# A change to a kernel

A Trainium2 kernel in Tile for eight cores. Each change is traced through the code before it is run; then its result is given, and at the end why.

## The inputs

From the reference program:

~~~python
D_MODEL = 1024
BATCH = 1
SEQ = 512
DEPTH = 1
D_MIX = D_MODEL
D_HGRN = D_MIX // 2
HGRN_HEAD_DIM = 128
HGRN_HEADS = D_HGRN // HGRN_HEAD_DIM
HGRN_CHUNK = 64
D_ATTN = D_MIX - D_HGRN
ATTN_HEAD_DIM = 64
ATTN_HEADS = D_ATTN // ATTN_HEAD_DIM
DILATED_PATTERNS = ((128, 1), (512, 4), (2048, 16))
D_IN_PROJ = 4 * D_HGRN + 3 * D_ATTN
N_EXPERTS = 32
TOP_K = 4
D_EXPERT = D_MODEL
SWIGLU_ALPHA = 1.702
SWIGLU_LIMIT = 7.0
MOE_BLOCK = 128
NORM_EPS = 1e-6
kernel_name = 'hymba_hgrn2_dilated_moe_block'
_drawn_inputs = setup_float32
def setup_float32(seed: int = 0) -> dict:
    key = jax.random.key(0)
    ks = jax.random.split(key, 16)
    f32 = jnp.float32
    nrm = lambda k, shape, scale: jax.random.normal(k, shape, f32) * scale
    return {
        'x': jax.random.normal(ks[0], (BATCH, SEQ, D_MODEL), f32),
        'norm1_g': 1.0 + nrm(ks[1], (DEPTH, D_MODEL), 0.02),
        'w_in': nrm(ks[2], (DEPTH, D_MODEL, D_IN_PROJ), D_MODEL ** -0.5),
        'hgrn_lb_logits': nrm(ks[3], (DEPTH + 1, D_HGRN), 0.5),
        'hgrn_norm_g': 1.0 + nrm(ks[4], (DEPTH, D_HGRN), 0.02),
        'attn_norm_g': 1.0 + nrm(ks[5], (DEPTH, D_ATTN), 0.02),
        'w_out': nrm(ks[6], (DEPTH, D_MIX, D_MODEL), D_MIX ** -0.5),
        'norm2_g': 1.0 + nrm(ks[7], (DEPTH, D_MODEL), 0.02),
        'router_w': nrm(ks[8], (DEPTH, D_MODEL, N_EXPERTS), D_MODEL ** -0.5),
        'router_b': nrm(ks[9], (DEPTH, N_EXPERTS), 0.01),
        'w_up': nrm(ks[10], (DEPTH, N_EXPERTS, D_MODEL, 2 * D_EXPERT), D_MODEL ** -0.5),
        'b_up': nrm(ks[11], (DEPTH, N_EXPERTS, 2 * D_EXPERT), 0.01),
        'w_down': nrm(ks[12], (DEPTH, N_EXPERTS, D_EXPERT, D_MODEL), D_EXPERT ** -0.5),
        'b_down': nrm(ks[13], (DEPTH, N_EXPERTS, D_MODEL), 0.01),
        'final_norm_g': 1.0 + nrm(ks[14], (D_MODEL,), 0.02),
    }
def setup_float32(seed=0):
    import zlib
    import numpy as np
    out = dict(_drawn_inputs(seed))
    spreads = {}
    factors = {'hgrn_norm_g': 3.163, 'b_up': 8.0, 'b_down': 8.0, 'final_norm_g': 2.872}
    for name, (base, spread) in spreads.items():
        noise = np.random.default_rng([zlib.crc32(name.encode()), seed]).standard_normal(out[name].shape)
        drawn = base * np.exp(spread * noise) if base else spread * noise
        out[name] = __import__('jax').numpy.asarray(drawn.astype(out[name].dtype))
    for name, factor in factors.items():
        out[name] = (out[name] * factor).astype(out[name].dtype)
    return out
def setup_inputs():
    return {k: jnp.asarray(v).astype(jnp.bfloat16) for k, v in setup_float32(0).items()}
~~~

## The kernel

This version passes the check below. Parts that the changes do not touch are left out, as marked.

~~~python
import numpy as np
import ml_dtypes
import concourse.bass as bass
import concourse.tile as tile
from concourse import mybir
from concourse.libnrt import PhysicalAddress, get_dma_mask_from_physical, logical_to_physical_core_id
F32 = mybir.dt.float32
BF16 = mybir.dt.bfloat16
F16 = mybir.dt.float16
U8 = mybir.dt.uint8
I32 = mybir.dt.int32
ALU = mybir.AluOpType
ACTF = mybir.ActivationFunctionType
AX = mybir.AxisListType
NP_BF16 = ml_dtypes.bfloat16
EPS = 1e-6
CAP = 128
LOG_FLOOR = float(np.exp(-10.0))
P = 128
GROUPS = [list(range(8))]
LANES = 8
def to_rank0(arm):
    phys = logical_to_physical_core_id(arm.logical - arm.logical % 8, arm.node_id_4)
    mask = get_dma_mask_from_physical(arm.pa.phys, phys)
    lanes = [1 << b for b in range(16) if mask >> b & 1][:LANES]
    assert len(lanes) == LANES
    pa = PhysicalAddress.from_phys(phys)
    return {"pid": pa.pnc, "routing_id": pa.rid, "dma_engine_mask": sum(lanes)}
def input_shard_spec():
    s8 = ("core_a", "core_b", "hbm")
    return {
        "w_up": (None, s8, None, None),
        "b_up": (None, s8, None),
        "w_down": (None, s8, None, None),
    }
def _consts():
    q = np.arange(P)[:, None]
    k = np.arange(P)[None, :]
    def mult(off):
        d = q - k + off
        c = ((d >= 0) & (d <= 128)).astype(np.uint8)
        c += (d >= 0) & (d % 4 == 0)
        c += (d >= 0) & (d % 16 == 0)
        return c
    codes = np.concatenate([mult(256), mult(128), mult(0)], axis=1)
    ustrict = (q < k).astype(NP_BF16)
    iota1 = np.tile(np.where(np.arange(P) < CAP, np.arange(1, P + 1), -9984)[None, :], (P, 1)).astype(NP_BF16)
    ident = np.eye(P).astype(NP_BF16)
    return np.concatenate([ident, ustrict, iota1], axis=1), codes
def kernel(tc, ins, outs):
    nc = tc.nc
    out = outs[0]
    V, S, G, T, SP = nc.vector, nc.scalar, nc.gpsimd, nc.tensor, nc.sync
    cb_np, cc_np = _consts()
    cb_d = nc.inline_tensor(cb_np, name="cb")
    cc_d = nc.inline_tensor(cc_np, name="cc")
    x_d = ins["x"][0]
    w_in_d = ins["w_in"][0]
    pid = nc.partition_id()
    import contextlib
    with contextlib.ExitStack() as es, nc.allow_non_contiguous_dma("small strided loads"), nc.allow_low_precision("16-bit pipeline"):
        wpool = es.enter_context(tc.sbuf_pool(name="wexp", bufs=2))
        cpool = es.enter_context(tc.sbuf_pool(name="const", bufs=1))
        ppool = es.enter_context(tc.psum_pool(name="psum", bufs=1))
        wox = contextlib.ExitStack()
        wopool = wox.enter_context(tc.sbuf_pool(name="wo", bufs=1, side="right"))
        mix = contextlib.ExitStack()
        def ps(tag, shape, dt=F32, bufs=2):
            return ppool.tile(shape, dt, name=tag, tag=tag, bufs=bufs)
        S.preload_act_table_set("natural_log_exp_and_others")
        zw = cpool.tile([P, 128], BF16, name="zw")
        V.memset(zw[:], 0.0)
        cb = cpool.tile([P, 384], BF16, name="cbt")
        ident = cb[:, 0:128]
        ustrict = cb[:, 128:256]
        iota1 = cb[:, 256:384]
        onesb = cpool.tile([P, P], BF16, name="onesb")
        ones = onesb[:]
        V.memset(ones, 1.0)
        sel = cpool.tile([P, 4, 64], BF16, name="sel")
        identf = cpool.tile([P, P], F32, name="identf")
        identh = cpool.tile([P, P], F16, name="identh")
        xrT = cpool.tile([P, 8, 64], BF16, name="xrT")
        grow = cpool.tile([16, P], BF16, name="grow")
        gcol = cpool.tile([P, 16], F32, name="gcol")
        gcatf = gcol[:, 0:8]
        g2f = gcol[:, 8:16]
        rw = cpool.tile([P, 8, 32], BF16, name="rw")
        rwf = cpool.tile([P, 8, 32], F32, name="rwf")
        rbb = cpool.tile([64, 32], BF16, name="rbb")
        bdn = cpool.tile([32, 1024], BF16, name="bdn")
        bur = cpool.tile([32, 256], BF16, name="bur")
        bu = cpool.tile([P, 2, 32], F32, name="bu")
        x1 = cpool.tile([64, 1024], F32, name="x1")
        eps = cpool.tile([P, 1], F32, name="eps")
        mhalf = cpool.tile([P, 1], F32, name="mhalf")
        V.memset(eps[:], EPS)
        G.memset(mhalf[:], -0.5)
        def rsqrt_act(o, i, tmp):
            S.activation(tmp, i, ACTF.Ln, bias=eps[0 : i.shape[0], :])
            return S.activation(o, tmp, ACTF.Exp, scale=-0.5)
        def rsqrt(o, i):
            G.tensor_scalar(o, i, EPS, None, ALU.add)
            G.tensor_tensor(o, o, mhalf[0 : o.shape[0], :], ALU.pow)
        mpool = mix.enter_context(tc.sbuf_pool(name="mix", bufs=1))
        xt = mpool.tile([P, 4, 1024], BF16, name="xt")
        w_in = mpool.tile([P, 8, 576], BF16, name="w_in")
        w_inh = w_in[:].bitcast(F16)
        cf = mpool.tile([P, 512], F32, name="cft")
        cu = mpool.tile([P, 512], U8, name="cut")
        codes = mpool.tile([P, 384], U8, name="codes")
        g1 = mpool.tile([8, P], BF16, name="g1")
        lbl = mpool.tile([P, 2], BF16, name="lbl")
        w_out = wopool.tile([P, 8, 1024], BF16, name="w_out")
        S.dma_start(out=cb[:, 0:128], in_=cb_d[:, 0:128])
        S.dma_start(out=g1[:], in_=ins["norm1_g"][0].rearrange("(k p) -> k p", p=P))
        for c in range(4):
            SP.dma_start(out=xt[:, c, :], in_=x_d[c * 128 : (c + 1) * 128, :])
        head = pid // 2
        offs = [(512 + head * 128, 0, 128), (head * 128, 128, 128), (2048 + pid * 64, 256, 64), (2560 + pid * 64, 320, 64),
                (1024 + pid * 64, 384, 64), (3072 + pid * 64, 448, 64), (1536 + pid * 64, 512, 64)]
        w_in_v = w_in_d.rearrange("(k p) c -> p k c", p=P)
        for off, o, n in offs:
            SP.dma_start(out=w_in[:, :, o : o + n], in_=w_in_v[:, :, bass.ds(off, n)])
        G.dma_start(out=lbl[:], in_=ins["hgrn_lb_logits"][:, :].rearrange("l c -> c l")[bass.ds(head * 128, 128), :])
        G.dma_start(out=codes[:], in_=cc_d[:, :])
        G.dma_start(out=grow[0:4, :], in_=ins["hgrn_norm_g"][0].rearrange("(k p) -> k p", p=P))
        G.dma_start(out=grow[4:8, :], in_=ins["attn_norm_g"][0].rearrange("(k p) -> k p", p=P))
        G.dma_start(out=grow[8:16, :], in_=ins["norm2_g"][0].rearrange("(k p) -> k p", p=P))
        G.dma_start(out=cb[:, 128:384], in_=cb_d[:, 128:384])
        wov = ins["w_out"][0].rearrange("(k p) c -> p k c", p=P)
        for k in range(0, 8, 4):
            SP.dma_start(out=w_out[:, k : k + 4, :], in_=wov[:, k : k + 4, :])
# ... lines 134 to 138 left out
        def alloc_expert(pu, pd_):
            wu.append(pu.tile([P, 8, 8, 256], BF16, name="wu", tag="wu"))
            wd.append(pd_.tile([P, 8, 1024], BF16, name="wd", tag="wd"))
# ... lines 142 to 145 left out
        def wdma(o, i):
            one = SP.dma_start(out=o, in_=i)
            if len(wq) >= 3:
                tc.add_manual_dep(one.ins, wq[-3].ins.name, sync_dep, reason="weight stream depth")
            if wq:
                tc.add_manual_dep(one.ins, wq[-1].ins.name, order_dep, reason="weight stream order")
            for n, after in gates:
                if len(wq) == n:
                    tc.add_manual_dep(one.ins, after.ins.name, sync_dep, reason="exchange first")
            wq.append(one)
        def load_up(e):
            uv = ins["w_up"][0, e].rearrange("(k p) c -> p k c", p=P)
            for j in range(8):
                for k in (0, 4) if (e, j) == (1, 3) else (0,):
                    n = 4 if (e, j) == (1, 3) else 8
                    wdma(wu[e][:, j, k : k + n, :], uv[:, k : k + n, j * 256 : (j + 1) * 256])
        def load_down(e):
            dv = ins["w_down"][0, e].rearrange("(k p) c -> p k c", p=P)
            for k, n in ((0, 2), (2, 1), (3, 1), (4, 2), (6, 2)) if e == 0 else ((0, 2), (2, 2), (4, 2), (6, 2)):
                wdma(wd[e][:, k : k + n, :], dv[:, k : k + n, :])
        def load_expert(e):
            load_up(e)
            load_down(e)
        def warm(n, after=None):
            pw = ps("mm", [P, 512], bufs=4)
            with contextlib.ExitStack() as st:
                if after is not None:
                    st.enter_context(tc.issue_after(after.ins))
                for _ in range(n):
                    one = T.matmul(pw[:], zw[:], zw[:].unsqueeze(1).broadcast_to([P, 4, 128]), start=True, stop=True)
            return one
        ssq = mpool.tile([P, 4], F32, name="ssq")
        r1 = mpool.tile([P, 4], F32, name="r1")
        lnt = mpool.tile([P, 4], F32, name="lnt")
        junk = mpool.tile([P, 1024], BF16, name="junk")
        g1f = mpool.tile([P, 8], F32, name="g1f")
        onesf = mpool.tile([P, P], F32, name="onesf")
        xT = mpool.tile([P, 8, 512], BF16, name="xT")
# ... lines 184 to 186 left out
        pt = ps("tp", [P, 1024], BF16)
# ... lines 188 to 197 left out
        rsqrt_act(r1[:], ssq[:], lnt[:])
        def scale_w(eng, o, n):
            eng.tensor_tensor(w_inh[:, :, o : o + n], w_in[:, :, o : o + n], g1f[:].unsqueeze(2).broadcast_to([P, 8, n]), ALU.mult)
        G.tensor_tensor(w_inh[:, 0:4, 0:128], w_in[:, 0:4, 0:128], g1f[:, 0:4].unsqueeze(2).broadcast_to([P, 4, 128]), ALU.mult)
# ... lines 202 to 204 left out
        scale_w(G, 384, 192)
        def proj(o):
            p_ = ps("mm", [P, 512], bufs=4)
            for k in range(8):
                T.matmul(p_[:], w_inh[:, k, o : o + 128], xT[:, k, :], start=k == 0, stop=k == 7)
            return p_
        lb = mpool.tile([P, 4], F32, name="lb")
        G.tensor_tensor(lb[:, 3:4], lbl[:, 1:2], lbl[:, 0:1], ALU.subtract)
# ... lines 213 to 217 left out
        lbf = mpool.tile([P, 1], F32, name="lbf")
# ... lines 219 to 221 left out
        for c in range(4):
            dg = mpool.tile([P, P], F32, name="dg", tag="dg", bufs=2)
            V.tensor_scalar(dg[:], identf[:], r1[:, c : c + 1], None, ALU.mult)
            T.matmul(prb[:, c * 128 : (c + 1) * 128], onesf[:], dg[:], start=True, stop=True)
        rB = mpool.tile([P, 512], F32, name="rB")
        S.copy(rB[:], prb[:])
        sig = mpool.tile([P, 512], F32, name="sig")
        lf = mpool.tile([P, 512], F32, name="lf")
        bb = mpool.tile([P, 512], F32, name="bb")
# ... lines 231 to 236 left out
        ksb = mpool.tile([P, 512], F16, name="ksb")
        G.tensor_scalar(ksb[:], sig[:], lb[:, 2:3], lb[:, 1:2], ALU.mult, ALU.add)
        pq = proj(128)
        qsb = mpool.tile([P, 512], F16, name="qsb")
# ... lines 241 to 243 left out
        aq = mpool.tile([64, 512], F16, name="aq")
        ak = mpool.tile([64, 512], F16, name="ak")
        dd = mpool.tile([P, 512], F32, name="dd", tag="dd0")
# ... lines 247 to 251 left out
        vav = mpool.tile([P, 4, 128], F16, name="vav")
        gr = mpool.tile([P, 4, 64], F32, name="gr")
        sg = mpool.tile([P, 4, 64], F32, name="sg")
        for c2 in range(2):
            p_ = ps("mm", [P, 2, 256], bufs=4)
            for c in range(2):
                for k in range(8):
                    t0 = (c2 * 2 + c) * 128
                    T.matmul(p_[:, c, 0:192], xT[:, k, t0 : t0 + 128], w_inh[:, k, 384:576], start=k == 0, stop=k == 7)
            rb2 = r1[:, c2 * 2 : c2 * 2 + 2].unsqueeze(2)
            for c in range(2):
                with tc.issue_after(lf0.ins):
                    S.activation(vav[:, c2 * 2 + c, :], p_[:, c, 0:128], ACTF.Copy, scale=r1[:, c2 * 2 + c : c2 * 2 + c + 1])
            with tc.issue_after(dd16.ins):
                V.tensor_tensor(gr[:, c2 * 2 : c2 * 2 + 2, :], p_[:, :, 128:192], rb2.broadcast_to([P, 2, 64]), ALU.mult)
        S.activation(sg[:], gr[:], ACTF.Exp, scale=-1.0)
        S.activation(sg[:], sg[:], ACTF.Ln, bias=onesf[:, 0:1])
# ... lines 269 to 271 left out
        rq = mpool.tile([P, 4], F32, name="rq")
        G.tensor_scalar(rq[:], r1[:], 128.0**-0.5, None, ALU.mult)
        lnm = mpool.tile([P, 512], F32, name="lnm")
# ... lines 275 to 284 left out
        mx = mpool.tile([P, 4], F32, name="mx")
        rs = mpool.tile([P, 4], F32, name="rs")
        pao = ps("y", [P, 512])
        def attend(i):
            n = (i + 1) * 128
            pS = ps("mm", [P, 512], bufs=4)
            T.matmul(pS[:, 0:n], aq[:, i * 128 : (i + 1) * 128], ak[:, 0:n], start=True, stop=True)
            sb_ = mpool.tile([P, 512], F32, name="sS", tag="sS", bufs=2)
            V.tensor_tensor_reduce(sb_[:, 0:n], pS[:, 0:n], cf[:, 512 - n : 512], -0.125, 1e30, ALU.add, ALU.min, mx[:, i : i + 1])
            pb = mpool.tile([P, 512], F16, name="pb", tag="pb", bufs=2)
# ... lines 295 to 298 left out
            pbT = mpool.tile([P, 512], F16, name="pbT", tag="pbT", bufs=2)
# ... lines 300 to 302 left out
        eq = mpool.tile([P, 512], F32, name="eq")
        ek = mpool.tile([P, 512], F32, name="ek")
# ... lines 305 to 309 left out
        nb = mpool.tile([P, 1], F32, name="nb")
        for B in (256, 128, 64, 32, 16):
            n = 512 // (2 * B)
            dd = mpool.tile([P, 512], F32, name="dd", tag="dd", bufs=2)
            pp = mpool.tile([P, 512], F16, name=f"pp{B}")
# ... lines 315 to 321 left out
            else:
                E = G if B in (32, 16) else V
# ... lines 324 to 331 left out
        pay = mpool.tile([P, 4, 132], F16, name="pay")
        V.reciprocal(rs[:], rs[:])
        rs8 = mpool.tile([P, 4], F32, name="rs8")
        V.tensor_scalar(rs8[:], rs[:], 0.125, None, ALU.mult)
        sa = mpool.tile([P, 4], F32, name="sa")
# ... lines 337 to 342 left out
        G.tensor_copy(xrT[:].rearrange("p k (t j) -> p k t j", t=4), xT_own)
        pd = ps("mm", [P, 512], bufs=4)
        po1 = ps("mm", [P, 512], bufs=4)
        po2 = ps("mm", [P, 512], bufs=4)
        for c in range(2):
            T.matmul(po1[:, c * 256 : (c + 1) * 256], lv[256][:, c * 128 : (c + 1) * 128], lv[256][:, 256:512], start=True, stop=True)
        T.matmul(po2[:, 0:128], lv[128][:, 0:128], lv[128][:, 128:256], start=True, stop=True)
        T.matmul(po2[:, 128:256], lv[128][:, 256:384], lv[128][:, 384:512], start=True, stop=True)
        for c in range(4):
            T.matmul(pd[:, c * 128 : (c + 1) * 128], ek[:, c * 128 : (c + 1) * 128], eq[:, c * 128 : (c + 1) * 128], start=True, stop=True)
        for B in (64, 32, 16):
            for g in range(512 // (2 * B)):
                s0 = g * 2 * B
                c, r = s0 // 128, s0 % 128
                T.matmul(pd[r : r + B, s0 + B : s0 + 2 * B], lv[B][:, s0 : s0 + B], lv[B][:, s0 + B : s0 + 2 * B], start=True, stop=True)
        Ad = mpool.tile([P, 512], F16, name="Ad")
        A1 = mpool.tile([P, 512], F16, name="A1")
        A2 = mpool.tile([P, 256], F16, name="A2")
# ... lines 361 to 365 left out
        rss = mpool.tile([P, 4], F32, name="rss")
# ... lines 367 to 381 left out
        pt = ps("tp", [P, 1024], BF16)
# ... lines 383 to 386 left out
        orx = cpool.tile([64, 8, 132], F16, name="orx")
# ... lines 388 to 393 left out
        wu.append(epool.tile([P, 8, 8, 256], BF16, name="wu2"))
        mpool = epool
        G.tensor_tensor(rwf[:], rw[:], g2f.unsqueeze(2).broadcast_to([P, 8, 32]), ALU.mult)
        rh = cpool.tile([64, 4], F32, name="rh")
        rl = cpool.tile([64, 4], F32, name="rl")
# ... lines 399 to 401 left out
        on = epool.tile([64, 512], F16, name="on", tag="tt")
        for h in range(4):
            V.tensor_scalar(on[:, h * 128 : (h + 1) * 128].rearrange("p (t v) -> p t v", t=2), orx[:, 2 * h : 2 * h + 2, 0:64], rh[:, h : h + 1], None, ALU.mult)
        onT = epool.tile([P, 8, 64], F16, name="onT")
        oa = epool.tile([64, 512], F16, name="oa", tag="sgm")
# ... lines 407 to 412 left out
        s2 = cpool.tile([64, 4], F32, name="s2")
        x1T = epool.tile([P, 8, 64], F32, name="x1T", tag="x1T")
        x1h = epool.tile([P, 8, 64], F16, name="x1h")
        x1q = epool.tile([P, 8, 64], BF16, name="x1q", tag="x1q")
        pl = ps("y", [P, 512])
        pss = ps("y", [P, 512])
        pt = ps("tp", [64, 1024], F16)
        for g in range(2):
            py = ps("mm", [P, 512], bufs=4)
            for m in range(4):
                for i, k in enumerate((4, 5, 6, 7, 0, 1, 2, 3)):
                    T.matmul(py[:, m * 64 : (m + 1) * 64], w_out[:, k, (g * 4 + m) * 128 : (g * 4 + m + 1) * 128], onT[:, k, :], start=i == 0, stop=i == 7)
            ks = slice(g * 4, g * 4 + 4)
            V.tensor_tensor(x1T[:, ks, :], py[:, 0:256].rearrange("p (k t) -> p k t", k=4), xrT[:, ks, :], ALU.add)
            S.activation(x1q[:, ks, :], x1T[:, ks, :], ACTF.Square)
            V.tensor_tensor(x1h[:, ks, :], x1T[:, ks, :], g2f[:, ks].unsqueeze(2).broadcast_to([P, 4, 64]), ALU.mult)
# ... lines 429 to 437 left out
        hall = [epool.tile([P, 4, 512], F16, name=f"hall{i}") for i in range(2)]
        h2p = [epool.tile([64, 512], F16, name=f"h2p{i}") for i in range(2)]
        V.tensor_scalar(h2p[0][:], pt[:, 0:512], s2[:, 2:3], None, ALU.mult)
        S.activation(h2p[1][:], pt[:, 512:1024], ACTF.Copy, scale=s2[:, 2:3])
        gall = epool.tile([P, 4, 32], F16, name="gall")
        with tc.collective(replica_groups=GROUPS, shared_outs=[hall[0][:], gall[:], hall[1][:]], sems=3) as cc_:
# ... lines 444 to 446 left out
            lg = epool.tile([64, 32], F32, name="lg")
            V.scalar_tensor_tensor(lg[:], pl[0:64, 0:32], s2[:, 2:3], rbb[:], ALU.mult, ALU.add)
            t8 = cpool.tile([64, 8], F32, name="t8")
            V.max(t8[:], lg[:])
            nm = cpool.tile([64, 4], F32, name="nm")
            V.tensor_scalar(nm[:, 0:1], t8[:, 0:1], -1.0, None, ALU.mult)
            ex = epool.tile([64, 32], F32, name="ex")
            ex_done = S.activation(ex[:], lg[:], ACTF.Exp, bias=nm[:, 0:1])
            gt = epool.tile([64, 32], F32, name="gt")
            V.scalar_tensor_tensor(gt[:], lg[:], t8[:, 3:4], ex[:], ALU.is_ge, ALU.mult, accum_out=nm[:, 1:2])
            V.reciprocal(nm[:, 2:3], nm[:, 1:2])
            gth = cpool.tile([64, 32], F16, name="gth")
# ... lines 459 to 466 left out
        wd.append(rpool.tile([P, 8, 1024], BF16, name="wd2"))
# ... lines 468 to 472 left out
        gbT = mpool.tile([32, 64], F16, name="gbT")
        pt = ps("tp", [P, 512], F16)
        T.transpose(pt[0:32, 0:64], gth[:], identh[0:64, 0:64])
        V.tensor_copy(gbT[:], pt[0:32, 0:64])
        for hf in range(2):
            py = ps("mm", [P, 512], bufs=4)
            with tc.issue_after(last_r.ins):
                for k in range(4):
                    T.matmul(py[0:64, k * 128 : (k + 1) * 128], x1T[:, hf * 4 + k, :], identf[:], start=k == 0, stop=False)
            T.matmul(py[0:64, :], gbT[:], bdn[:, hf * 512 : (hf + 1) * 512], start=False, stop=True)
            with tc.issue_after(ex_done.ins):
                S.copy(x1[:, hf * 512 : (hf + 1) * 512], py[0:64, :])
        pt = ps("tp", [P, 512], BF16)
        for pr_ in range(2):
            T.transpose(pt[:, pr_ * 32 : pr_ * 32 + 32], bur[:].rearrange("p (j t) -> p t j", t=2)[:, pr_, :], ident[0:32, 0:32])
        V.tensor_copy(bu[:], pt[:, 0:64].rearrange("p (t m) -> p t m", t=2))
        big = wpool.tile([P, 8, 4, 512], BF16, name="big", tag="wu")
        fgb = epool.tile([P, 256], BF16, name="fgb")
        def load_fgb(hf):
            one = SP.dma_start(out=fgb[hf * 32 : (hf + 1) * 32, :], in_=ins["final_norm_g"][hf * 256 : (hf + 1) * 256].unsqueeze(0).broadcast_to([32, 256]))
            tc.add_manual_dep(one.ins, wq[-1].ins.name, order_dep, reason="after the weight stream")
        x1hl = x1[:].bitcast(BF16).rearrange("p (d i) -> p i d", i=2)
        G.tensor_tensor(x1hl[:, 0, :], x1[:], x1hl[:, 1, :], ALU.subtract)
        s16 = epool.tile([P, 16], BF16, name="s16")
# ... lines 497 to 500 left out
        fold = epool.tile([P, P], F32, name="fold")
# ... lines 502 to 506 left out
        mk = epool.tile([P, 4, 4], BF16, name="mk")
# ... lines 508 to 512 left out
        for c in range(4):
            for d in range(c):
                T.matmul(pp_[:, c * 4 : c * 4 + 4], ones, mk[:, d, :], start=d == 0, stop=False)
            T.matmul(pp_[:, c * 4 : c * 4 + 4], ustrict, mk[:, c, :], start=c == 0, stop=True)
        cnt = epool.tile([P, 5], I32, name="cnt")
        V.tensor_scalar(cnt[:, 0:4], pc_[:, 0:4], 1.0, float(CAP), ALU.max, ALU.min)
        pos = epool.tile([P, 4, 4], F32, name="pos")
        V.scalar_tensor_tensor(pos[:].rearrange("p c e -> p (c e)"), pp_[:, 0:16], 1.0, mk[:].rearrange("p c e -> p (c e)"), ALU.add, ALU.mult)
        Ss = epool.tile([P, 4, 4, 128], BF16, name="Ss", tag="Ss")
        def select(e):
            for c in range(4):
                one = V.tensor_scalar(Ss[:, c, e, :], iota1, pos[:, c, e : e + 1], None, ALU.is_equal)
            return one
        placed = select(0)
        gsp = epool.tile([P, 4, 4], F16, name="gsp")
        over = epool.tile([P, 1], F32, name="over")
        with tc.issue_after(placed.ins):
            V.tensor_copy(gsp[:], gsl)
            V.tensor_reduce(over[:], pc_[:, 0:4], AX.X, ALU.max)
            V.tensor_scalar(cnt[:, 4:5], over[:], float(CAP), None, ALU.is_gt)
        why = "clamped to 1..128 on the vector engine"
        ET = mybir.EngineType
        engs = (ET.PE, ET.Activation, ET.DVE)
        _, nv = nc.values_load_multi_w_load_instructions(cnt[0:1, 0:4], engines=engs, min_val=1, max_val=CAP, skip_runtime_bounds_check_because=why)
        _, (over1,) = nc.values_load_multi_w_load_instructions(cnt[0:1, 4:5], engines=engs + (ET.SP,), min_val=0, max_val=1, skip_runtime_bounds_check_because="a comparison's result")
        shp = {}
        for eng in (T, S, V):
            regs = [eng.shape_register(e) for e in range(4)]
            one = eng.move_shape(regs, [[(1, nv[e])] for e in range(4)])
            shp[eng] = (regs, one)
        blocks = [[eng.shape_register(4 + e) for e in range(4)] for eng in (S, V)]
        shp4 = [eng.move_shape(b_, [[(1, nv[e]), (128, 4)] for e in range(4)]) for eng, b_ in zip((S, V), blocks)]
        def dyn(eng, e, ap):
            return ap.shape_from_register(shp[eng][0][e])
        XT = []
        def gather(e):
            XT.append(epool.tile([P, 8, 128], BF16, name="XT", tag="XT", bufs=2))
            for kh in range(2):
                pg = ps("mm", [P, 512], bufs=4)
                for k in range(4):
                    for c in range(4):
                        T.matmul(dyn(T, e, pg[:, k * 128 : (k + 1) * 128]), hall[kh][:, c, k * 128 : (k + 1) * 128], dyn(T, e, Ss[:, c, e, :]), start=c == 0, stop=c == 3)
                src = pg[:].rearrange("p (k s) -> p k s", k=4).shape_from_register(blocks[kh][e])
                dst = XT[e][:, kh * 4 : kh * 4 + 4, :].shape_from_register(blocks[kh][e])
                if kh == 0:
                    S.activation(dst, src, ACTF.Copy)
                else:
                    one = V.tensor_copy(dst, src)
            return one
        hold = [tc.issue_after(one.ins) for _, one in shp.values()] + [tc.issue_after(one.ins) for one in shp4]
        for h_ in hold:
            es.enter_context(h_)
        with tc.issue_after(gather(0).ins):
            for e in range(1, 4):
                select(e)
        pgs = ps("y", [P, 512])
        gs = epool.tile([P, 4], F32, name="gs")
        STt = epool.tile([P, 4, 512], BF16, name="STt")
        for e in range(4):
            for c in range(4):
                T.matmul(pgs[:, e : e + 1], Ss[:, c, e, :], gsp[:, c, e : e + 1], start=c == 0, stop=c == 3)
            pt = ps("tp", [P, 512], BF16)
            for c in range(4):
                T.transpose(pt[:, c * 128 : (c + 1) * 128], Ss[:, c, e, :], ident)
            S.copy(STt[:, e, :], pt[:])
        V.tensor_copy(gs[:], pgs[:, 0:4])
        ggs = [epool.tile([P, 4, 128], BF16, name=f"gg{i}") for i in range(2)]
        lls = [epool.tile([P, 4, 128], BF16, name=f"ll{i}") for i in range(2)]
        for t_ in ggs + lls:
            G.memset(t_[:], 0.0)
        Ysb = epool.tile([P, 4, 1024], BF16, name="Ysb")
        pre = [big[:, 6, :, :], big[:, 7, :, :]]
        def early(i):
            hf, c = divmod(i, 4)
            py = ps("mm", [P, 512], bufs=4)
            for e in range(3):
                T.matmul(py[:], STt[:, e, c * 128 : (c + 1) * 128], Ysb[:, e, hf * 512 : (hf + 1) * 512], start=e == 0, stop=e == 2)
            if i % 2 == 0:
                V.tensor_copy(pre[hf][:, c, :], py[:])
            else:
                S.copy(pre[hf][:, c, :], py[:])
        def spill():
            bu_ = big[:, 2:6, :, :].rearrange("p m b c -> p m (b c)").rearrange("p m (k c) -> p m k c", k=8)
            w_ = bu_.rearrange("p m k (j t) -> p k m t j", t=2)
            wdx = wpool.tile([P, 8, 1024], BF16, name="wd", tag="wd")
            gsx = epool.tile([P, 1], F32, name="gsx")
            xt_ = epool.tile([P, 8, 128], BF16, name="XT", tag="XT", bufs=2)
            stx = epool.tile([P, 512], BF16, name="x1q", tag="x1q")
            hid = epool.tile([P, 8, 128], BF16, name="hid", tag="hid", bufs=2)
            tmp = [epool.tile([P, 4, 128], BF16, name=n_, tag=n_) for n_ in ("sgm", "tt")]
            for _ in range(-(-512 // CAP) - 1):
                V.tensor_scalar(pos[:], pos[:], -float(CAP), None, ALU.add)
                for e in range(4):
                    uv = ins["w_up"][0, e].rearrange("(k p) c -> p k c", p=P)
                    dv = ins["w_down"][0, e].rearrange("(k p) c -> p k c", p=P)
                    S.dma_start(out=wdx[:], in_=dv)
                    for c in range(4):
                        V.tensor_scalar(Ss[:, c, 0, :], iota1, pos[:, c, e : e + 1], None, ALU.is_equal)
                    for kh in range(2):
                        pg = ps("mm", [P, 512], bufs=4)
                        for k in range(4):
                            for c in range(4):
                                T.matmul(pg[:, k * 128 : (k + 1) * 128], hall[kh][:, c, k * 128 : (k + 1) * 128], Ss[:, c, 0, :], start=c == 0, stop=c == 3)
                        V.tensor_copy(xt_[:, kh * 4 : kh * 4 + 4, :], pg[:].rearrange("p (k s) -> p k s", k=4))
                    pgx = ps("y", [P, 512])
                    pt = ps("mm", [P, 512], BF16, bufs=4)
                    for c in range(4):
                        T.matmul(pgx[:, 0:1], Ss[:, c, 0, :], gsp[:, c, e : e + 1], start=c == 0, stop=c == 3)
                        T.transpose(pt[:, c * 128 : (c + 1) * 128], Ss[:, c, 0, :], ident)
                    V.tensor_copy(gsx[:], pgx[:, 0:1])
                    V.tensor_copy(stx[:], pt[:])
                    for mg in range(2):
                        pgl = ps("mm", [P, 512], bufs=4)
                        pli = ps("mm", [P, 512], bufs=4)
                        for m in range(4):
                            j = (mg * 4 + m) * 256
                            S.dma_start(out=bu_[:, m, :, :], in_=uv[:, :, j : j + 256])
                        for m in range(4):
                            col = e * 8 + mg * 4 + m
                            ms = slice(m * 128, (m + 1) * 128)
                            for t_, pt_ in ((0, pgl), (1, pli)):
                                for k in range(8):
                                    T.matmul(pt_[:, ms], w_[:, k, m, t_, :], xt_[:, k, :], start=k == 0, stop=k == 7)
                            V.tensor_scalar(ggs[0][:, m, :], pgl[:, ms], bu[:, 0, col : col + 1], 7.0, ALU.add, ALU.min)
                            V.tensor_scalar(lls[0][:, m, :], pli[:, ms], bu[:, 1, col : col + 1], 7.0, ALU.add, ALU.min)
                        swiglu(ggs[0], lls[0], hid[:, mg * 4 : (mg + 1) * 4, :], tmp)
                    for hf in range(2):
                        py = ps("y", [P, 512])
                        for m in range(8):
                            T.matmul(py[:], hid[:, m, :], wdx[:, m, hf * 512 : (hf + 1) * 512], start=m == 0, stop=m == 7)
                        V.tensor_scalar(Ysb[:, 3, hf * 512 : (hf + 1) * 512], py[:], gsx[:], None, ALU.mult)
                    for hf in range(2):
                        for c in range(4):
                            py = ps("mm", [P, 512], bufs=4)
                            T.matmul(py[:], stx[:, c * 128 : (c + 1) * 128], Ysb[:, 3, hf * 512 : (hf + 1) * 512], start=True, stop=True)
                            V.tensor_tensor(pre[hf][:, c, :], py[:], pre[hf][:, c, :], ALU.add)
        def swiglu(gg, ll, o, tmp=None):
            sgm, tt = tmp or [epool.tile([P, 4, 128], BF16, name=n_, tag=n_) for n_ in ("sgm", "tt")]
            S.activation(sgm[:], gg[:], ACTF.Sigmoid, scale=1.702)
            V.tensor_scalar(tt[:], ll[:], -7.0, 7.0, ALU.max, ALU.min)
            V.scalar_tensor_tensor(tt[:], tt[:], 1.0, gg[:], ALU.add, ALU.mult)
            V.tensor_tensor(o, tt[:], sgm[:], ALU.mult)
        def residual(a):
            for q in range(4):
                for i in range(2):
                    T.matmul(px[a][q * 32 : (q + 1) * 32, 0:256], ident[0:64, a * 32 : (a + 1) * 32], x1hl[:, i, q * 256 : (q + 1) * 256], start=i == 0, stop=False)
        yT = epool.tile([P, 8, 128], BF16, name="yT", tag="x1T")
        G.memset(yT[:], 0.0)
        def down_t(e, hid, pyt, mg):
            for m in range(mg * 4, mg * 4 + 4):
                for d in range(8):
                    T.matmul(dyn(T, e, pyt[d // 4][:, d % 4 * 128 : (d % 4 + 1) * 128]), wd[e][:, m, d * 128 : (d + 1) * 128], dyn(T, e, hid[:, m, :]), start=m == 0 and d % 4 == 0, stop=m == 7 and d % 4 == 3)
            for h in range(2) if mg else ():
                S.activation(yT[:, h * 4 : h * 4 + 4, :].shape_from_register(blocks[0][e]), pyt[h][:].rearrange("p (b s) -> p b s", b=4).shape_from_register(blocks[0][e]), ACTF.Copy)
        def rows(e):
            pt = ps("tp", [P, 1024], BF16)
            for d in range(8):
                T.transpose(pt[:, d * 128 : (d + 1) * 128], yT[:, d, :], ident)
            V.tensor_scalar(Ysb[:, e, 0:512], pt[:, 0:512], gs[:, e : e + 1], None, ALU.mult)
            S.activation(Ysb[:, e, 512:1024], pt[:, 512:1024], ACTF.Copy, scale=gs[:, e : e + 1])
        def down(e, hid, late):
            pys = [ps("y", [P, 512]) for _ in range(2)]
            for m in range(8):
                for hf in range(2):
                    T.matmul(pys[hf][:], hid[:, m, :], wd[e][:, m, hf * 512 : (hf + 1) * 512], start=m == 0, stop=m == 7)
                if m % 2 and m // 2 < len(late):
                    early(late[m // 2])
                if e == 3 and m % 4 == 3:
                    residual(m // 4)
            V.tensor_scalar(Ysb[:, e, 0:512], pys[0][:], gs[:, e : e + 1], None, ALU.mult)
            S.activation(Ysb[:, e, 512:1024], pys[1][:], ACTF.Copy, scale=gs[:, e : e + 1])
        half = lambda i: big[:, i, :, :].rearrange("p (t b) d -> p t (b d)", b=2)
        ysb = [half(4), half(5)]
        yrx = [half(0), half(1)]
        def combine_early():
            pcs = [ps("mm", [P, 512], bufs=4) for _ in range(4)]
            for c in range(4):
                T.matmul(pcs[c][:], identh[:], pre[1][:, c, :], start=True, stop=False)
            return pcs
        def combine(a, pcs):
            for t in range(2):
                c = a * 2 + t
                py = ps("y", [P, 512])
                T.matmul(py[:], STt[:, 3, c * 128 : (c + 1) * 128], Ysb[:, 3, 0:512], start=True, stop=True)
                V.tensor_tensor(ysb[a][:, t, 0:512], py[:], pre[0][:, c, :], ALU.add)
                T.matmul(pcs[c][:], STt[:, 3, c * 128 : (c + 1) * 128], Ysb[:, 3, 512:1024], start=False, stop=True)
                S.copy(ysb[a][:, t, 512:1024], pcs[c][:])
        for e in range(4):
            if e == 1:
                load_expert(3)
                for q in range(4):
                    load_fgb(q)
            uv = wu[e][:].rearrange("p m k (j t) -> p k m t j", t=2)
            hid = epool.tile([P, 8, 128], BF16, name="hid", tag="hid", bufs=2)
            for mg in range(2):
                pgl = ps("mm", [P, 512], bufs=4)
                pli = ps("mm", [P, 512], bufs=4)
                for m in range(4):
                    if e > 0 and mg == 0 and m == 1:
                        rows(e - 1)
                    if e == 3 and mg * 4 + m > 0:
                        early(mg * 4 + m - 1)
                    for t_, pt_ in ((0, pgl), (1, pli)):
                        for k in range(8):
                            T.matmul(dyn(T, e, pt_[:, m * 128 : (m + 1) * 128]), uv[:, k, mg * 4 + m, t_, :], dyn(T, e, XT[e][:, k, :]), start=k == 0, stop=k == 7)
                gg, ll = ggs[mg], lls[mg]
                for m in range(4):
                    col = e * 8 + mg * 4 + m
                    V.tensor_scalar(dyn(V, e, gg[:, m, :]), dyn(V, e, pgl[:, m * 128 : (m + 1) * 128]), bu[:, 0, col : col + 1], 7.0, ALU.add, ALU.min)
                    S.activation(dyn(S, e, ll[:, m, :]), dyn(S, e, pli[:, m * 128 : (m + 1) * 128]), ACTF.Identity, bias=bu[:, 1, col : col + 1])
                swiglu(gg, ll, hid[:, mg * 4 : (mg + 1) * 4, :])
            if e < 3:
                gather(e + 1)
                pyt = [ps("y", [P, 512]) for _ in range(2)]
                down_t(e, hid, pyt, 0)
                down_t(e, hid, pyt, 1)
            else:
                px = [ps("tp", [P, 512]) for _ in range(2)]
                early(7)
                for arm in tc.Switch({en: over1 for en in engs + (ET.SP,)}, 2):
                    if arm == 1:
                        spill()
                    tc.keep_in_program_order(S.preload_act_table_set("natural_log_exp_and_others"))
                    pcs = combine_early()
                    down(e, hid, ())
                    combine(0, pcs)
                    combine(1, pcs)
        s3 = epool.tile([P, 8], F32, name="s3")
        jk = epool.tile([P, 256], BF16, name="jk", tag="x1q")
        of = [epool.tile([P, 256], BF16, name=f"of{a}", tag=g_) for a, g_ in enumerate(("x1T", "Ss"))]
        fin = [nc.dram_tensor(f"fin{a}", (256, 1024), BF16)[:, :] for a in range(2)]
        fin_by = [f_.rearrange("(t r j) (q d) -> r q t j d", t=2, r=8, q=4) for f_ in fin]
        with tc.collective(replica_groups=GROUPS, shared_outs=yrx + fin, sems=4) as cc_:
            incs, sums = [], []
            for a in range(2):
                incs.append(cc_.remote_dma_broadcast_einops(yrx[a], ysb[a], remote_sem=cc_.sems[a], rearrange="R (S j) t d -> S (R j) t d"))
            for a in range(2):
                cc_.wait_inc(cc_.sems[a], incs[a], acquire=[yrx[a]])
                for q in range(4):
                    for t in range(2):
                        last_s = T.matmul(px[a][q * 32 : (q + 1) * 32, 0:256], sel[:, a * 2 + t, a * 32 : (a + 1) * 32], yrx[a][:, t, q * 256 : (q + 1) * 256], start=False, stop=t == 1)
            for a in range(2):
                with tc.issue_after(scaled.ins) if a else contextlib.nullcontext():
                    S.activation(jk[:], px[a][:, 0:256], ACTF.Square, scale=1.0 / 32, accum_out=s3[:, a * 4 : a * 4 + 1])
                pq_ = ps("y", [P, 512])
                with tc.issue_after(last_s.ins):
                    T.matmul(pq_[:, 0:1], fold[:], s3[:, a * 4 : a * 4 + 1], start=True, stop=True)
                scaled = rsqrt_act(s3[:, a * 4 + 1 : a * 4 + 2], pq_[:, 0:1], s3[:, a * 4 + 2 : a * 4 + 3])
                V.scalar_tensor_tensor(of[a][:], px[a][:, 0:256], s3[:, a * 4 + 1 : a * 4 + 2], fgb[:], ALU.mult, ALU.mult)
            for arm in tc.SwitchCoreId([ET.Pool, ET.SP], n=256):
                rank = arm.logical % 8
                for a in range(2):
                    cc_.remote_dma(fin_by[a][rank], of[a][:], remote_sem=cc_.sems[2 + a], **to_rank0(arm))
                if rank == 0:
                    for a in range(2):
                        cc_.wait_inc(cc_.sems[2 + a], 8 * LANES, acquire=[fin[a]])
                        SP.dma_start(out=out[0, a * 256 : (a + 1) * 256, :], in_=fin[a])
~~~

## The check

Each version is built for the chip and then run in the instruction-level simulator with its race detector on. The run must end, and the outputs must be finite and agree with the reference within bounds. A version can fail by a data race, a semaphore race, a deadlock, NaN or inf, wrong values, a read of memory that it has not written, or a refusal by the build. The simulator fills memory that was never written with NaN and refuses most reads of bytes that still belong to an earlier tile. Tile gives a tile its slot at its first write; tiles of one tag take their slots in the order in which the code first writes them, while other ready work may be reordered; a deadlock over slots is found when the kernel is built.

## Change 1, to the kernel above

~~~diff
--- before.py
+++ after.py
@@ -58,6 +58,7 @@
     w_in_d = ins["w_in"][0]
     pid = nc.partition_id()
     import contextlib
+    import itertools
     with contextlib.ExitStack() as es, nc.allow_non_contiguous_dma("small strided loads"), nc.allow_low_precision("16-bit pipeline"):
         wpool = es.enter_context(tc.sbuf_pool(name="wexp", bufs=2))
         cpool = es.enter_context(tc.sbuf_pool(name="const", bufs=1))
@@ -591,7 +592,8 @@
                 V.tensor_copy(pre[hf][:, c, :], py[:])
             else:
                 S.copy(pre[hf][:, c, :], py[:])
-        def spill():
+        def spill(banks):
+            bank = itertools.cycle(banks)
             bu_ = big[:, 2:6, :, :].rearrange("p m b c -> p m (b c)").rearrange("p m (k c) -> p m k c", k=8)
             w_ = bu_.rearrange("p m k (j t) -> p k m t j", t=2)
             wdx = wpool.tile([P, 8, 1024], BF16, name="wd", tag="wd")
@@ -609,21 +611,21 @@
                     for c in range(4):
                         V.tensor_scalar(Ss[:, c, 0, :], iota1, pos[:, c, e : e + 1], None, ALU.is_equal)
                     for kh in range(2):
-                        pg = ps("mm", [P, 512], bufs=4)
+                        pg = next(bank)
                         for k in range(4):
                             for c in range(4):
                                 T.matmul(pg[:, k * 128 : (k + 1) * 128], hall[kh][:, c, k * 128 : (k + 1) * 128], Ss[:, c, 0, :], start=c == 0, stop=c == 3)
                         V.tensor_copy(xt_[:, kh * 4 : kh * 4 + 4, :], pg[:].rearrange("p (k s) -> p k s", k=4))
                     pgx = ps("y", [P, 512])
-                    pt = ps("mm", [P, 512], BF16, bufs=4)
+                    pt = next(bank)[:].bitcast(BF16)[:, 0:512]
                     for c in range(4):
                         T.matmul(pgx[:, 0:1], Ss[:, c, 0, :], gsp[:, c, e : e + 1], start=c == 0, stop=c == 3)
                         T.transpose(pt[:, c * 128 : (c + 1) * 128], Ss[:, c, 0, :], ident)
                     V.tensor_copy(gsx[:], pgx[:, 0:1])
                     V.tensor_copy(stx[:], pt[:])
                     for mg in range(2):
-                        pgl = ps("mm", [P, 512], bufs=4)
-                        pli = ps("mm", [P, 512], bufs=4)
+                        pgl = next(bank)
+                        pli = next(bank)
                         for m in range(4):
                             j = (mg * 4 + m) * 256
                             S.dma_start(out=bu_[:, m, :, :], in_=uv[:, :, j : j + 256])
@@ -643,7 +645,7 @@
                         V.tensor_scalar(Ysb[:, 3, hf * 512 : (hf + 1) * 512], py[:], gsx[:], None, ALU.mult)
                     for hf in range(2):
                         for c in range(4):
-                            py = ps("mm", [P, 512], bufs=4)
+                            py = next(bank)
                             T.matmul(py[:], stx[:, c * 128 : (c + 1) * 128], Ysb[:, 3, hf * 512 : (hf + 1) * 512], start=True, stop=True)
                             V.tensor_tensor(pre[hf][:, c, :], py[:], pre[hf][:, c, :], ALU.add)
         def swiglu(gg, ll, o, tmp=None):
@@ -677,18 +679,14 @@
                     T.matmul(pys[hf][:], hid[:, m, :], wd[e][:, m, hf * 512 : (hf + 1) * 512], start=m == 0, stop=m == 7)
                 if m % 2 and m // 2 < len(late):
                     early(late[m // 2])
-                if e == 3 and m % 4 == 3:
-                    residual(m // 4)
             V.tensor_scalar(Ysb[:, e, 0:512], pys[0][:], gs[:, e : e + 1], None, ALU.mult)
             S.activation(Ysb[:, e, 512:1024], pys[1][:], ACTF.Copy, scale=gs[:, e : e + 1])
         half = lambda i: big[:, i, :, :].rearrange("p (t b) d -> p t (b d)", b=2)
         ysb = [half(4), half(5)]
         yrx = [half(0), half(1)]
-        def combine_early():
-            pcs = [ps("mm", [P, 512], bufs=4) for _ in range(4)]
+        def combine_early(pcs):
             for c in range(4):
                 T.matmul(pcs[c][:], identh[:], pre[1][:, c, :], start=True, stop=False)
-            return pcs
         def combine(a, pcs):
             for t in range(2):
                 c = a * 2 + t
@@ -729,11 +727,17 @@
             else:
                 px = [ps("tp", [P, 512]) for _ in range(2)]
                 early(7)
+                residual(0)
+                residual(1)
+                pcs = [ps("mm", [P, 512], bufs=4) for _ in range(4)]
+                combine_early(pcs)
                 for arm in tc.Switch({en: over1 for en in engs + (ET.SP,)}, 2):
                     if arm == 1:
-                        spill()
+                        for p_ in pcs:
+                            T.matmul(p_[:], zw[:], STt[:, 3, :], start=False, stop=True)
+                        spill(pcs)
+                        combine_early(pcs)
                     tc.keep_in_program_order(S.preload_act_table_set("natural_log_exp_and_others"))
-                    pcs = combine_early()
                     down(e, hid, ())
                     combine(0, pcs)
                     combine(1, pcs)
~~~

### Trace

1. The hunks, in order.
   - `import itertools` is added beside `contextlib`.
   - `spill(banks)` takes a list and makes a cyclic iterator; no memory is touched.
   - In `spill`, `pg`, `pt`, `pgl`, `pli` and the last `py` come from `next(bank)` instead of tag "mm". `pt` becomes a BF16 view of an F32 bank. `pgx` and the down-projection `py` stay on "y".
   - `down` loses its two `residual` calls, which write `px` (tag "tp").
   - `combine_early` takes `pcs` instead of making it.
   - Before the Switch: `residual(0)`, `residual(1)`, four "mm" tiles, `combine_early(pcs)`. In arm 1: a zero matmul on each of `pcs`, `spill(pcs)`, and a second `combine_early(pcs)`.

2. Could the four `pcs` tiles starve another "mm" tile? They now hold all four slots from before the Switch until `combine(1, pcs)`. In the arms, `down(e, hid, ())` has an empty `late`, so `early` is never called; its tiles are `pys` on "y". `combine` makes `py` on "y". In `spill` the "mm" requests were `pg`, `pt`, `pgl`, `pli` and the final `py`, and each is replaced. After the Switch only `pq_` is made, on "y". Nothing asks for a fifth "mm" slot.

3. Can `pcs` get its slots at all? With e = 3 and mg = 1 the first writes of the tag run: `early(3)`'s tile, `pgl`, `pli`, `early(4)`, `early(5)`, `early(6)`, then `early(7)`, then `pcs[0..3]`. The `early` tiles are drained by `V.tensor_copy` or `S.copy` into `pre`. `pgl` and `pli` are drained by the `V.tensor_scalar` and `S.activation` into `gg` and `ll`, and none of these waits for `pcs`. `pcs[3]` additionally reads `pre[1][:, 3, :]`, written by `early(7)` through `S.copy`, whose `py` comes earlier in the tag. There is no cycle.

4. Are the bytes that `combine_early` reads written by then? `early(i)` with hf = i // 4 fills `pre[1]` for i = 4, 5, 6 and 7. The first three are called in the mg = 1 loop at m = 1, 2, 3, and `early(7)` stands before the new lines. Each matmul of `combine_early` reads one whole [128, 512] block, so all are written. `identh` and `pre[1]` are the operands it had before.

5. Does moving `residual` ahead read anything early? It reads `ident` and `x1hl`; the printed halves come from `S.copy(x1...)` and the G subtraction, long before. Its targets `px[a]` are two "tp" tiles first written here. The preceding "tp" user is `rows(2)`, called at e = 3, mg = 0, m = 1; its reads into `Ysb` release the slot without needing `px`. In the arms no "tp" tile is made, since `spill` has `pt` on a bank and `rows` is not called.

6. Is the open accumulation in `px` preserved? Trip q = 0: start on i = 0, add on i = 1, output partitions 0–31. Trip q = 3: partitions 96–127. By the Trainium skill's PSUM page, a first matmul clears bits over its bank and written quadrants only, so q = 1 does not disturb q = 0. Nothing in either arm writes these two banks: `down`, `combine` and `spill` use "y" and the `pcs` banks. The `sel` matmuls with `start=False` then add onto set bits, as intended.

7. Arm 0: is the `pcs` sum intact? Each bank gets one start matmul covering 512 columns and all 128 partitions, so all its bits are set. `down` writes "y" banks. Then `T.matmul(pcs[c][:], STt[:, 3, ...], ..., start=False, stop=True)` adds, and `S.copy` reads. The result is pre[1] plus expert 3, with the operands and order of the old code.

8. Arm 1: does the zero matmul do harm? `zw` is [128, 128] BF16 zero from `V.memset`; `STt[:, 3, :]` is [128, 512] BF16, filled by `S.copy` for every e. The product is a [128, 512] block of finite zeros, one full bank, and it ends the open group. The old partial sum is then useless, and every later user of the bank begins with start or a transpose.

9. Cycle by hand. For the first e: `pg` on banks 0 and 1, `pt` on 2, `pgl`/`pli` on 3 and 0, then 1 and 2, then eight `py` on 3, 0, 1, 2, 3, 0, 1, 2. That makes 15 draws, so the next e begins at bank 3. Do two live tensors of one trip share a bank? `pt` on 2 is copied to `stx` before `pli` of mg = 1 takes bank 2. `pg` on bank 0 is copied to `xt_` before `pli` of mg = 0. `pgl` and `pli` of a trip always differ. At the second e: `pg` 3, 0; `pt` 1; pairs (2, 3), (0, 1); `py` from 2. Neighbours again differ, and the last e keeps the same cyclic pattern. A reused bank is the same tile, so a write after an earlier read is a tracked dependence by Tile.

10. Is the `pt` view legal? `next(bank)[:].bitcast(BF16)` turns 512 F32 columns into 1024 BF16 ones; `[:, 0:512]` is the low 1024 bytes. Four transposes of BF16 `Ss` write 128 columns each, contiguous and of even length, starting on 256-byte steps. The PSUM page says such runs land each element at its own address. `V.tensor_copy(stx[:], pt[:])` reads exactly those 512 columns. Remaining bits do not matter because the next user of that bank sets start.

11. After `spill`, does the rerun of `combine_early(pcs)` count anything twice? It has `start=True` on full banks, so spill leftovers are overwritten, and it reads `pre[1]` after the V additions. The first copy's PE reads of `pre[1]` precede those V writes as tracked reads. `combine` takes `pre[0]` directly. Each contribution enters once.

12. Engines in the arms: PE, Activation and DVE, plus SP in the Switch; the additions are PE only. The `preload_act_table_set` line keeps its place before `down`, and the moved matmuls use no activation table. SBUF does not grow, and PSUM keeps the tags "mm" 4, "y" 2, "tp" 2, eight banks.

13. The riskiest new access is the group opened in `pcs` before the Switch and continued inside an arm. Arm 0 has no other writer of those banks, and arm 1 restarts them with `T.matmul(pcs[c][:], identh[:], pre[1][:, c, :], start=True, stop=False)`. No fault followed from any step. The forecast is that this version passes, with the remaining doubt lying in how the builder carries an open tile into the Switch.

Verdict before the run: it passes the check (chance of passing: 86 in 100).

### Result

The version passed the check.

## Why change 1 passed

A near version deadlocked:

~~~text
concourse.bass_interp.DeadlockException: Deadlock detected!
Tile mm_2142 (needed by I-2143, InstMatmult from kernel.py::615) is waiting for a slot of tag 'mm' (without tag= or offset=, a tile's tag is its name) of pool 'psum' (bufs=4); all of that tag's slots are held by mm_2079, mm_2080, mm_2081, mm_2082.
If the tiles on a line above must be live at the same time, raise bufs= for their tag or give some of them another tag.
Core 0, ins I-2144, InstMatmult from kernel.py::615 deadlocked waiting for instruction I-2143, InstMatmult from kernel.py::615 to start in instruction I-2144
[cut]
~~~

From that version to this one (the hunks that bear on the fault; one other is left out):

~~~diff
--- before.py
+++ after.py
@@ -592,5 +593,6 @@
             else:
                 S.copy(pre[hf][:, c, :], py[:])
-        def spill():
+        def spill(banks):
+            bank = itertools.cycle(banks)
             bu_ = big[:, 2:6, :, :].rearrange("p m b c -> p m (b c)").rearrange("p m (k c) -> p m k c", k=8)
             w_ = bu_.rearrange("p m k (j t) -> p k m t j", t=2)
@@ -610,5 +612,5 @@
                         V.tensor_scalar(Ss[:, c, 0, :], iota1, pos[:, c, e : e + 1], None, ALU.is_equal)
                     for kh in range(2):
-                        pg = ps("mm", [P, 512], bufs=4)
+                        pg = next(bank)
                         for k in range(4):
                             for c in range(4):
@@ -616,5 +618,5 @@
                         V.tensor_copy(xt_[:, kh * 4 : kh * 4 + 4, :], pg[:].rearrange("p (k s) -> p k s", k=4))
                     pgx = ps("y", [P, 512])
-                    pt = ps("mm", [P, 512], BF16, bufs=4)
+                    pt = next(bank)[:].bitcast(BF16)[:, 0:512]
                     for c in range(4):
                         T.matmul(pgx[:, 0:1], Ss[:, c, 0, :], gsp[:, c, e : e + 1], start=c == 0, stop=c == 3)
@@ -623,6 +625,6 @@
                     V.tensor_copy(stx[:], pt[:])
                     for mg in range(2):
-                        pgl = ps("mm", [P, 512], bufs=4)
-                        pli = ps("mm", [P, 512], bufs=4)
+                        pgl = next(bank)
+                        pli = next(bank)
                         for m in range(4):
                             j = (mg * 4 + m) * 256
@@ -644,5 +646,5 @@
                     for hf in range(2):
                         for c in range(4):
-                            py = ps("mm", [P, 512], bufs=4)
+                            py = next(bank)
                             T.matmul(py[:], stx[:, c * 128 : (c + 1) * 128], Ysb[:, 3, hf * 512 : (hf + 1) * 512], start=True, stop=True)
                             V.tensor_tensor(pre[hf][:, c, :], py[:], pre[hf][:, c, :], ALU.add)
@@ -683,9 +685,7 @@
         ysb = [half(4), half(5)]
         yrx = [half(0), half(1)]
-        def combine_early():
-            pcs = [ps("mm", [P, 512], bufs=4) for _ in range(4)]
+        def combine_early(pcs):
             for c in range(4):
                 T.matmul(pcs[c][:], identh[:], pre[1][:, c, :], start=True, stop=False)
-            return pcs
         def combine(a, pcs):
             for t in range(2):
@@ -730,9 +730,12 @@
                 residual(0)
                 residual(1)
-                pcs = combine_early()
+                pcs = [ps("mm", [P, 512], bufs=4) for _ in range(4)]
+                combine_early(pcs)
                 for arm in tc.Switch({en: over1 for en in engs + (ET.SP,)}, 2):
                     if arm == 1:
-                        spill()
-                        pcs = combine_early()
+                        for p_ in pcs:
+                            T.matmul(p_[:], zw[:], STt[:, 3, :], start=False, stop=True)
+                        spill(pcs)
+                        combine_early(pcs)
                     tc.keep_in_program_order(S.preload_act_table_set("natural_log_exp_and_others"))
                     down(e, hid, ())
~~~

The change takes all four "mm" slots before the Switch: `pcs = [ps("mm", [P, 512], bufs=4) for _ in range(4)]`, and `combine` reads them only inside the arms. Any new "mm" tile first written in an arm before that must wait for a slot that only later code frees.

The near version kept `pg = ps("mm", [P, 512], bufs=4)` in `spill`. Its message names mm_2142 waiting for tag 'mm' with bufs=4 and mm_2079 to mm_2082 holding every slot. By the hunk headers, line 615 of the near version is the `T.matmul` into `pg` in `spill`, so mm_2142 is a `pg`. The four holders have consecutive numbers below it, as the list in the `combine_early()` before the Switch makes them. In the near version `spill` ran before arm 1's second `combine_early()`, which itself asked for four more.

Here `pg`, `pt`, `pgl`, `pli` and the last `py` come from `next(bank)`, and arm 1 calls `combine_early(pcs)` on the same tiles, so no fifth "mm" tile is requested. By the code, the values hold because each reuse is the same tile, ordered by tracked reads, and the second `combine_early(pcs)` restarts every bank with `start=True` from the updated `pre[1]`.

In the kernel before the change, `pcs = combine_early()` stood inside the arm, after `spill()`, so the slots were free. That the four slots are still held when `spill` asks comes from the message. In the near version arm 1 rebinds `pcs` and never reads the first four tiles, and they are held there all the same.

The trace in hindsight. The forecast was right. Step 2 decided it: every "mm" request in `spill` and the arms is replaced, so four held slots suffice. Steps 9 and 11 support the values: 2 + 1 + 4 + 8 = 15 draws per expert, and a restart on full banks.

One step is loosely worded. Step 8 says "every later user of the bank begins with start or a transpose", which holds of accumulation groups and not of single matmuls: `combine` ends with `T.matmul(pcs[c][:], STt[:, 3, ...` at `start=False`, after the restart, and `pgl`/`pli` add with k > 0. Each later group does begin that way, so the conclusion stands.

The pass settles step 13's doubt about a tile held open into the Switch for the build and for the arm that the simulator took. Nothing printed shows that the inputs took arm 1, so its values rest on the trace. Whether the chip agrees was not run.

To carry over. When PSUM tiles that fill every slot of a tag are moved ahead of a branch and read inside it, check every arm for further requests of that tag, including in rarely taken helpers; where a helper reuses the held tiles, check that the accumulation is restarted afterwards.
